# A change to a kernel

A Trainium2 kernel in Tile. Each change is traced through the code before it is run; then its result is given, and at the end why.

## The inputs

From the reference program:

~~~python
D_MODEL = 2048
BATCH = 1
SEQ = 256
DEPTH = 1
GRID_W = 64
N_MEM = 256
NA_HEADS = 8
NA_HEAD_DIM = 128
NA_MAX_ROWS = 8
NA_COLS = 16
RET_HEADS = 8
RET_QK_DIM = 128
RET_V_DIM = 256
RET_CHUNK = 128
ROPE_BASE = 10000.0
XA_HEADS = 4
XA_HEAD_DIM = 256
D_FF = 4 * D_MODEL
N_BRANCH = 3
EPS = 1e-6
NA_W = NA_HEADS * NA_HEAD_DIM
RET_QK_W = RET_HEADS * RET_QK_DIM
RET_V_W = RET_HEADS * RET_V_DIM
XA_W = XA_HEADS * XA_HEAD_DIM
IN_SPLITS = (NA_W, NA_W, NA_W, RET_QK_W, RET_QK_W, RET_V_W, RET_V_W, XA_W, D_MODEL, D_MODEL, D_MODEL)
D_IN = sum(IN_SPLITS)
kernel_name = 'hybrid_na_retention_memxattn_encoder'
_drawn_inputs = setup_inputs
def setup_inputs(seed: int = 0) -> dict:
    key = jax.random.key(seed)
    ks = jax.random.split(key, 24)
    f32 = jnp.float32
    def nrm(k, shape, scale):
        return jax.random.normal(k, shape, f32) * scale
    def gain(k, shape):
        return 1.0 + 0.02 * jax.random.normal(k, shape, f32)
    e = 5.0 + np.arange(RET_HEADS, dtype=np.float32)
    base_logit = jnp.asarray(np.log(np.power(2.0, e) - 1.0).astype(np.float32))
    return {
        'x': nrm(ks[0], (BATCH, SEQ, D_MODEL), 1.0),
        'mem': nrm(ks[1], (BATCH, N_MEM, D_MODEL), 1.0),
        'norm_mix_g': gain(ks[2], (DEPTH, D_MODEL)),
        'w_in': nrm(ks[3], (DEPTH, D_MODEL, D_IN), D_MODEL ** -0.5),
        'na_q_norm_g': gain(ks[4], (DEPTH, NA_HEAD_DIM)),
        'na_k_norm_g': gain(ks[5], (DEPTH, NA_HEAD_DIM)),
        'na_rpb': nrm(ks[6], (DEPTH, NA_HEADS, 2 * NA_MAX_ROWS - 1, 2 * NA_COLS - 1), 0.02),
        'ret_decay_logit_fwd': base_logit[None] + nrm(ks[7], (DEPTH, RET_HEADS), 0.01),
        'ret_decay_logit_bwd': base_logit[None] + nrm(ks[8], (DEPTH, RET_HEADS), 0.01),
        'ret_gn_g': gain(ks[9], (DEPTH, RET_V_W)),
        'mem_norm_g': gain(ks[10], (DEPTH, D_MODEL)),
        'w_mem_kv': nrm(ks[11], (DEPTH, D_MODEL, 2 * XA_W), D_MODEL ** -0.5),
        'xa_q_norm_g': gain(ks[12], (DEPTH, XA_HEAD_DIM)),
        'xa_k_norm_g': gain(ks[13], (DEPTH, XA_HEAD_DIM)),
        'w_br_na': nrm(ks[14], (DEPTH, NA_W, D_MODEL), NA_W ** -0.5),
        'w_br_ret': nrm(ks[15], (DEPTH, RET_V_W, D_MODEL), RET_V_W ** -0.5),
        'w_br_mem': nrm(ks[16], (DEPTH, XA_W, D_MODEL), XA_W ** -0.5),
        'w_out': nrm(ks[17], (DEPTH, D_MODEL, D_MODEL), D_MODEL ** -0.5),
        'norm_ffn_g': gain(ks[18], (DEPTH, D_MODEL)),
        'w_ff1': nrm(ks[19], (DEPTH, D_MODEL, D_FF), D_MODEL ** -0.5),
        'w_ff2': nrm(ks[20], (DEPTH, D_FF, D_MODEL), D_FF ** -0.5),
    }
def setup_inputs(seed=0):
    import zlib
    import numpy as np
    out = dict(_drawn_inputs(seed))
    spreads = {}
    factors = {'norm_mix_g': 3.82,
     'na_q_norm_g': 113.234,
     'na_k_norm_g': 35.403,
     'na_rpb': 200.0,
     'ret_gn_g': 22.584,
     'mem_norm_g': 21.984,
     'xa_q_norm_g': 21.981,
     'xa_k_norm_g': 8.0,
     'norm_ffn_g': 12.071}
    for name, (base, spread) in spreads.items():
        noise = np.random.default_rng([zlib.crc32(name.encode()), seed]).standard_normal(out[name].shape)
        drawn = base * np.exp(spread * noise) if base else spread * noise
        out[name] = __import__('jax').numpy.asarray(drawn.astype(out[name].dtype))
    for name, factor in factors.items():
        out[name] = (out[name] * factor).astype(out[name].dtype)
    return out
~~~

## The kernel

This version passes the check below. Parts that the changes do not touch are left out, as marked.

~~~python
import math
from contextlib import ExitStack
import numpy as np
from numpy.lib.stride_tricks import sliding_window_view
import concourse.bass as bass
import concourse.tile as tile
from concourse import mybir
from concourse.masks import make_identity
from concourse._compat import with_exitstack
F32 = mybir.dt.float32
F32R = mybir.dt.float32r
AF = mybir.ActivationFunctionType
ALU = mybir.AluOpType
AX = mybir.AxisListType
P = 128
D = 2048
S = 256
NT = S // P
KT = D // P
CW = 512
UK = 2
DFF = 4 * D
GRID_W = 64
NA_H, NA_D = 8, 128
RET_H, RET_QK, RET_V = 8, 128, 256
XA_H, XA_D = 4, 256
EPS = 1e-6
GAINS = [("g_mix", KT), ("g_ffn", KT), ("g_mem", KT), ("g_gn", KT), ("ret_logits", 2 * RET_H),
         ("gq", 1), ("gk", 1), ("gxq", 2), ("gxk", 2)]
TABLES = [("mask", S), ("cos", NT * 64), ("sin", NT * 64), ("dist_f", 3 * P), ("dist_b", 3 * P)]
class Task:
    def __init__(self, gen, after=()):
        self.gen = gen
        self.after = list(after)
        self.done = False
        self.want, self.not_before = None, 0
    def ready(self, now):
        return now >= self.not_before and all(a.done for a in self.after)
    def step(self, now):
        try:
            want = next(self.gen)
        except StopIteration:
            self.done = True
            return
        self.want, delay = want if want is not None else (None, 1)
        self.not_before = now + delay
@with_exitstack
def encoder_layer(ctx: ExitStack, tc: tile.TileContext, a, out):
    nc = tc.nc
    const = ctx.enter_context(tc.tile_pool(name="const", bufs=1))
    wp = ctx.enter_context(tc.tile_pool(name="wp", bufs=4))
    qp = ctx.enter_context(tc.tile_pool(name="qp", bufs=30))
    wk = ctx.enter_context(tc.tile_pool(name="wk", bufs=12))
    st = ctx.enter_context(tc.tile_pool(name="st", bufs=4))
    ps_m = ctx.enter_context(tc.tile_pool(name="ps_m", bufs=2, space=bass.MemoryType.PSUM))
    ps_t = ctx.enter_context(tc.tile_pool(name="ps_t", bufs=2, space=bass.MemoryType.PSUM))
    ps_s = ctx.enter_context(tc.tile_pool(name="ps_s", bufs=2, space=bass.MemoryType.PSUM))
    f = lambda t: t.bitcast(F32)
    def load_pack(name, parts, after=None):
        t = const.tile([P, sum(w for _, w in parts)], F32, name=f"c_{name}")
        if after is not None:
# ... lines 62 to 68 left out
    cst = load_pack("gains", GAINS)
    warm = const.tile([P, 1], F32, name="warm")
    nc.vector.memset(warm, 0.0)
    nc.scalar.activation(warm, warm, AF.Copy)
    def split(hi, lo, src, scale=None):
        if scale is None:
            nc.scalar.activation(hi, src, AF.Copy)
            nc.vector.tensor_tensor(lo, src, f(hi), op=ALU.subtract)
        else:
            nc.scalar.activation(hi, src, AF.Copy, scale=scale)
            nc.vector.scalar_tensor_tensor(lo, src, scale, f(hi), op0=ALU.mult, op1=ALU.subtract)
    def mm3(o, lh, ll, rh, rl, start, stop):
        nc.tensor.matmul(o, lhsT=lh, rhs=rh, start=start, stop=False)
        nc.tensor.matmul(o, lhsT=lh, rhs=rl, start=False, stop=False)
        nc.tensor.matmul(o, lhsT=ll, rhs=rh, start=False, stop=stop)
    def t2(name, dt=F32):
        return wk.tile([P, NT, S], dt, name=name, tag="t2")
    def t2f(name):
        return t2(name).rearrange("p t s -> p (t s)")
    def quad(name, dt=F32R):
        return qp.tile([P, 4, S], dt, name=name, tag="quad")
    def quad_f(name):
        return quad(name, F32).rearrange("p a s -> p (a s)").rearrange("p (t c) -> p t c", t=NT)
    class Lhs:
        def __init__(self, name):
            self.name, self.q = name, {}
        def quads(self, i):
            if i not in self.q:
                self.q[i] = [quad(f"{self.name}{i}_{x}") for x in ("hi", "lo")]
            return self.q[i]
# ... lines 99 to 111 stand in the diff
        u = st.tile([P, 8], F32, name="rs_u")
        y0 = st.tile([P, 8], F32, name="rs_y0")
        t = st.tile([P, 8], F32, name="rs_t")
        y = st.tile([P, 8], F32, name="rs_y") if dst is None else dst
        nc.gpsimd.tensor_scalar(u[:, :n], ss, 1.0 / count, EPS, op0=ALU.mult, op1=ALU.add)
        nc.gpsimd.tensor_tensor(y0[:, :n], u[:, :n], neg_half[:, :n], op=ALU.pow)
        nc.vector.tensor_tensor(t[:, :n], y0[:, :n], y0[:, :n], op=ALU.mult)
        nc.vector.tensor_tensor(t[:, :n], t[:, :n], u[:, :n], op=ALU.mult)
        nc.vector.tensor_scalar(t[:, :n], t[:, :n], -0.5, 1.5, op0=ALU.mult, op1=ALU.add)
        nc.vector.tensor_tensor(y[:, :n], y0[:, :n], t[:, :n], op=ALU.mult)
        return y
    hT = Lhs("hT")
    r_x = const.tile([P, 8], F32, name="r_x")
    r_m = const.tile([P, 8], F32, name="r_m")
    def load_T(src, k0, n=UK):
        xt = t2("xt_in")
        for j in range(0, UK, n):
            nc.sync.dma_start(xt[:, j:j + n, :], src[:, k0 + j:k0 + j + n, :])
        return xt
    def split_T(dst, xt, g, k0):
        for j in range(UK):
            split(*dst.at(k0 + j), xt[:, j, :], g[:, k0 + j:k0 + j + 1])
    def stats_task(src, dst):
        nh = D // CW
        ss = const.tile([P, NT, nh], F32, name=f"ss_{src.tensor.name}")
        for h in range(nh):
            for t in range(NT):
                xx = wk.tile([P, CW], F32, name="x_in", bufs=1)
                nc.sync.dma_start(xx, src[t * P:(t + 1) * P, h * CW:(h + 1) * CW])
                yield
                nc.scalar.activation(xx, xx, AF.Square, accum_out=ss[:, t, h:h + 1])
        s2 = st.tile([P, NT], F32, name="s2")
        nc.vector.tensor_reduce(s2, ss, axis=AX.X, op=ALU.add)
        rsqrt_mean(s2, NT, D, dst)
    tasks = []
    def spawn(gen, after=()):
        t = Task(gen, after)
        tasks.append(t)
        return t
    def run_tasks(now, n=2):
        given = set()
        for t in list(tasks):
            if n == 0:
                break
            if t.ready(now) and t.want not in given:
                if t.want is not None:
                    given.add(t.want)
                t.step(now)
                n -= 1
# ... lines 161 to 179 stand in the diff
        for j, s in enumerate(parts(i)):
            nc.sync.dma_start(raw[:, s], w[u][:, s])
# ... lines 182 to 189 stand in the diff
        raw = raws.pop(i)
        hi = wp.tile([P, UK, CW], F32R, name="w_hi")
        lo = wp.tile([P, UK, CW], F32R, name="w_lo")
        for s in parts(i):
# ... lines 194 to 222 stand in the diff
    def transposes(src, blocks):
        pt = ps_t.tile([P, 4, P], F32, name="pt")
        for j, b in enumerate(blocks):
            nc.tensor.transpose(pt[:, j, :], src[:, b * P:(b + 1) * P], ident)
        return pt
    def new_T(name):
        return [quad(f"{name}_{x}") for x in ("hi", "lo")]
    def normed_T(acc, r, width, gains, dstT):
        nh = CW // width
        raw = []
        for t in range(NT):
            q = t2f("qraw")
            nc.scalar.activation(q, acc[t], AF.Copy)
            raw.append(q)
        def go():
            yield None, 1 if len(units_done) > KT else 5
            ssq = st.tile([P, NT, 4], F32, name="ssq")
            for t in range(NT):
                sq = t2f("junk")
                nc.scalar.activation(sq, raw[t], AF.Square, scale=r[:, t:t + 1])
                nc.vector.tensor_reduce(ssq[:, t, :nh], sq.rearrange("p (h d) -> p h d", h=nh), axis=AX.X, op=ALU.add)
                yield
            ssv = ssq[:, :, :nh] if nh == 4 else ssq[:, :, 0:nh]
            if nh == 4:
                y = rsqrt_mean(ssq.rearrange("p t h -> p (t h)"), NT * nh, width)
                ys = [y[:, t * nh:(t + 1) * nh] for t in range(NT)]
            else:
                ys = []
                for t in range(NT):
                    ys.append(rsqrt_mean(ssv[:, t, :], nh, width))
            for t in range(NT):
                nc.vector.tensor_scalar_mul(ys[t][:, :nh], ys[t][:, :nh], r[:, t:t + 1])
                rv = raw[t].rearrange("p (h d) -> p h d", h=nh)
                nc.vector.tensor_tensor(
                    rv, rv, ys[t][:, :nh].unsqueeze(2).broadcast_to([P, nh, width]), op=ALU.mult)
            yield "pt", 4
            for t in range(NT):
                pt = transposes(raw[t], range(4))
                for js, g in gains:
                    split(dstT[0][:, js, t * P:(t + 1) * P], dstT[1][:, js, t * P:(t + 1) * P],
                          pt[:, js, :], g)
                if t == 0:
                    yield "pt", 1
        return go()
    def new_v():
        return [quad(f"v_{x}").rearrange("p a s -> p (a s)").rearrange("p (t c) -> p t c", t=NT)
                for x in ("hi", "lo")]
    def evac_v(acc, r, v):
        for t in range(NT):
            split(v[0][:, t, :], v[1][:, t, :], acc[t], r[:, t:t + 1])
    def transposed_split(e):
        pt = ps_t.tile([P, 2, S], F32, name="pt")
        for qt in range(NT):
            for kt in range(NT):
                nc.tensor.transpose(pt[:, kt, qt * P:(qt + 1) * P], e[:, qt, kt * P:(kt + 1) * P], ident)
        pT = [t2(f"pT_{x}", F32R) for x in ("hi", "lo")]
        split(pT[0], pT[1], pt)
        return pT
    def softmax_rows(e, src, m):
        nm = st.tile([P, 1], F32, name="nm")
        nc.vector.tensor_scalar_mul(nm, m, -1.0)
        sm = st.tile([P, 1], F32, name="sm", bufs=8)
        nc.scalar.activation(e, src, AF.Exp, bias=nm, accum_out=sm)
        ri = st.tile([P, 1], F32, name="ri")
        nc.vector.reciprocal(ri, sm)
        nc.vector.tensor_scalar_mul(e, e, ri)
    na_env = {}
    def na_head(h, qkT, j, v, hv, oT):
        bias = t2("na_bias")
        nc.gpsimd.dma_start(bias, a["rpb"][h])
        yield None, 2
        nc.vector.tensor_tensor(bias, bias, cst["mask"].unsqueeze(1).broadcast_to([P, NT, S]), op=ALU.add)
        yield "ps", 2
        s = ps_s.tile([P, NT, S], F32, name="ps")
        for qt in range(NT):
            q = slice(qt * P, (qt + 1) * P)
            mm3(s[:, qt, :], qkT[0][:, j, q], qkT[1][:, j, q], qkT[0][:, 2 + j, :], qkT[1][:, 2 + j, :], True, True)
# ... lines 300 to 309 left out
        o = ps_s.tile([P, NT, S], F32, name="ps")
        for kt in range(NT):
# ... lines 312 to 316 left out
        s = ps_s.tile([P, NT, S], F32, name="ps")
# ... lines 318 to 330 left out
        o = ps_s.tile([P, NT, S], F32, name="ps")
# ... lines 332 to 337 left out
    def decay_task():
# ... lines 339 to 342 left out
        V = nc.vector
        V.scalar_tensor_tensor(ax, x, -1.0, x, op0=ALU.mult, op1=ALU.max)
        nc.scalar.activation(z, ax, AF.Exp, scale=-1.0)
        V.tensor_scalar(p_, z, 2.0, None, op0=ALU.add)
        V.reciprocal(p_, p_)
        V.tensor_tensor(s_, z, p_, op=ALU.mult)
        V.tensor_tensor(q, s_, s_, op=ALU.mult)
# ... lines 350 to 353 left out
        V.scalar_tensor_tensor(p_, p_, 1.0, s_, op0=ALU.add, op1=ALU.mult)
        V.tensor_scalar(lg, x, 0.0, None, op0=ALU.min)
# ... lines 356 to 367 left out
    def ret_qk(acc, dstT):
        rot = []
        for t in range(NT):
# ... lines 371 to 373 left out
            cos, sin = cst["cos"][:, t], cst["sin"][:, t]
# ... lines 375 to 377 left out
            nc.vector.scalar_tensor_tensor(
                q.rearrange("p (n d) -> p n d", d=64), acc[t].rearrange("p (n d) -> p n d", d=64),
                rt, cos.unsqueeze(1).broadcast_to([P, 8, 64]), op0=ALU.mult, op1=ALU.mult)
            nc.vector.scalar_tensor_tensor(bv[:, :, 0, :], av[:, :, 1, :], rt, sb4, op0=ALU.mult, op1=ALU.mult)
            nc.vector.scalar_tensor_tensor(bv[:, :, 1, :], av[:, :, 0, :], rt, sb4, op0=ALU.mult, op1=ALU.mult)
            qv = q.rearrange("p (n x d) -> p n x d", x=2, d=64)
            nc.vector.tensor_tensor(qv[:, :, 0, :], qv[:, :, 0, :], bv[:, :, 0, :], op=ALU.subtract)
            nc.vector.tensor_tensor(qv[:, :, 1, :], qv[:, :, 1, :], bv[:, :, 1, :], op=ALU.add)
            rot.append(q)
        def go():
            for t in range(NT):
                yield "pt", 2 - t
                pt = transposes(rot[t], range(4))
                split(dstT[0][:, :, t * P:(t + 1) * P], dstT[1][:, :, t * P:(t + 1) * P], pt)
        return go()
    def ret_head(h, j, qkT, v, gs, oT):
        Fd = na_env["Fd"]
        yield "ps", 2
        s = ps_s.tile([P, NT, S], F32, name="ps")
        for kt in range(NT):
            k = slice(kt * P, (kt + 1) * P)
            mm3(s[:, kt, :], qkT[0][:, 2 + j, k], qkT[1][:, 2 + j, k], qkT[0][:, j, :], qkT[1][:, j, :], True, True)
        pr = t2("pr")
        for kt in range(NT):
            nc.vector.tensor_tensor(pr[:, kt, :], s[:, kt, :], Fd[h][:, P * (1 - kt):P * (1 - kt) + S], op=ALU.mult)
        prT = [t2(f"prT_{x}", F32R) for x in ("hi", "lo")]
        split(prT[0], prT[1], pr)
        yield "ps", 2
        o = ps_s.tile([P, NT, S], F32, name="ps")
        c = slice(j * RET_V, (j + 1) * RET_V)
        for qt in range(NT):
            q = slice(qt * P, (qt + 1) * P)
            for kt in range(NT):
                mm3(o[:, qt, :], prT[0][:, kt, q], prT[1][:, kt, q], v[0][:, kt, c], v[1][:, kt, c],
                    kt == 0, kt == NT - 1)
# ... lines 413 to 417 left out
        rstd = rsqrt_mean(mv[:, :, 1], NT, 1)
        z = t2("z")
        for qt in range(NT):
            nc.vector.tensor_scalar(z[:, qt, :], o[:, qt, :], mv[:, qt, 0:1], rstd[:, qt:qt + 1],
                                    op0=ALU.subtract, op1=ALU.mult)
        nc.vector.tensor_tensor(z, z, gs[:, :, c], op=ALU.mult)
        yield "pt", 3
        pt = ps_t.tile([P, 2, S], F32, name="pt")
        for qt in range(NT):
            for et in range(2):
                nc.tensor.transpose(pt[:, et, qt * P:(qt + 1) * P], z[:, qt, et * P:(et + 1) * P], ident)
        for et in range(2):
            g = cst["g_gn"][:, 2 * h + et:2 * h + et + 1]
            split(*oT.at(2 * h + et), pt[:, et, :], g)
    def w_chunk(name, c):
        return a[name][c]
    def consts_task():
        make_identity(nc, ident)
        nc.vector.tensor_scalar_mul(cst["gq"], cst["gq"], NA_D ** -0.5)
        nc.vector.tensor_scalar_mul(cst["gxq"], cst["gxq"], XA_D ** -0.5)
        yield None, 14
        cst.update(load_pack("tables", TABLES, r_x[:, 0:1]))
        for n in ("cos", "sin"):
            cst[n] = cst[n].rearrange("p (t d) -> p t d", t=NT)
    spawn(consts_task())
    spawn(stats_task(a["x"], r_x))
    memT = Lhs("memT")
    def mem_task():
        xt = []
        for k in range(0, KT + 2 * UK, UK):
            if k < KT:
                xt.append(load_T(a["memT"], k))
# ... lines 450 to 457 stand in the diff
        wi[0] += 1
        return w_chunk("w_in", c)
    for g in range(2):
        st_g = {"tasks": [], "T": []}
        def done_qk(acc, st_g=st_g):
            T = new_T("na_qkT")
            st_g["T"].append(T)
            st_g["tasks"].append(spawn(normed_T(acc, r_x, NA_D, [
                (slice(0, 2), cst["gq"][:, 0:1]), (slice(2, 4), cst["gk"][:, 0:1])], T)))
        def done_v(acc, st_g=st_g, g=g):
            v = new_v()
            evac_v(acc, r_x, v)
            for hh in range(4):
                spawn(na_head(4 * g + hh, st_g["T"][hh // 2], hh % 2, v, hh, env["oT_na"]),
                      [st_g["tasks"][hh // 2]])
        chunk(win(), hT, KT, done_qk)
        chunk(win(), hT, KT, done_qk)
        chunk(win(), hT, KT, done_v)
    for g in range(2):
        st_g = {}
        def done_k(acc, st_g=st_g):
            st_g["k"] = new_T("xa_kT")
            st_g["tk"] = spawn(normed_T(acc, r_m, XA_D, [
                (slice(dt, 4, 2), cst["gxk"][:, dt:dt + 1]) for dt in range(2)], st_g["k"]))
        def done_v(acc, st_g=st_g):
            st_g["v"] = new_v()
            evac_v(acc, r_m, st_g["v"])
        def done_q(acc, st_g=st_g, g=g):
            st_g["q"] = new_T("xa_qT")
            tq = spawn(normed_T(acc, r_x, XA_D, [
                (slice(dt, 4, 2), cst["gxq"][:, dt:dt + 1]) for dt in range(2)], st_g["q"]))
            for j in range(2):
                spawn(xa_head(2 * g + j, st_g["q"], st_g["k"], st_g["v"], j, env["oT_mem"]), [tq, st_g["tk"]])
        chunk(w_chunk("w_mem_kv", 2 * g), memT, KT, done_k)
        chunk(w_chunk("w_mem_kv", 2 * g + 1), memT, KT, done_v)
        chunk(win(), hT, KT, done_q)
    def branch(wname, oT_key, nkt, first, last):
        for c in range(4):
            gate = {}
            def done_gate(acc, gate=gate):
                sg = quad_f("sg")
                for t in range(NT):
                    nc.scalar.activation(sg[:, t, :], acc[t], AF.Sigmoid, scale=r_x[:, t:t + 1])
                gate["sg"] = sg
            def done_br(acc, gate=gate, c=c):
                if first:
                    env["merged", c] = quad_f("merged")
                m = env["merged", c]
                for t in range(NT):
                    if first:
                        nc.vector.tensor_tensor(m[:, t, :], acc[t], gate["sg"][:, t, :], op=ALU.mult)
                    else:
                        tmp = t2f("junk")
                        nc.vector.tensor_tensor(tmp, acc[t], gate["sg"][:, t, :], op=ALU.mult)
                        nc.vector.tensor_tensor(m[:, t, :], m[:, t, :], tmp, op=ALU.add)
                if last:
                    def go():
                        for t in range(NT):
                            yield "pt", 2 - t
                            pt = transposes(m[:, t, :], range(4))
                            split(*env["mT"].at(4 * c, 4, slice(t * P, (t + 1) * P)), pt)
                    spawn(go())
            chunk(win(), hT, KT, done_gate)
            chunk(w_chunk(wname, c), env[oT_key], nkt, done_br)
    branch("w_br_na", "oT_na", 8, True, False)
    branch("w_br_mem", "oT_mem", 8, False, False)
    for g in range(4):
        st_g = {}
        def done_qk(acc, st_g=st_g):
            st_g["T"] = new_T("ret_qkT")
            st_g["t"] = spawn(ret_qk(acc, st_g["T"]))
        def done_v(acc, st_g=st_g):
            st_g["v"] = new_v()
            evac_v(acc, r_x, st_g["v"])
        def done_g(acc, st_g=st_g, g=g):
            gs = quad_f("gs")
            for t in range(NT):
                nc.scalar.activation(gs[:, t, :], acc[t], AF.Sigmoid, scale=r_x[:, t:t + 1])
                nc.vector.scalar_tensor_tensor(gs[:, t, :], acc[t], r_x[:, t:t + 1], gs[:, t, :],
                                               op0=ALU.mult, op1=ALU.mult)
            for j in range(2):
                spawn(ret_head(2 * g + j, j, st_g["T"], st_g["v"], gs, env["oT_ret"]), [st_g["t"]])
        chunk(win(), hT, KT, done_qk)
        chunk(win(), hT, KT, done_v)
# ... lines 542 to 548 stand in the diff
            for t in range(NT):
                nc.vector.tensor_tensor(x1[:, t, :], acc[t], x1[:, t, :], op=ALU.add)
            def go():
                for t in range(NT):
                    junk = t2f("junk")
                    nc.scalar.activation(junk, x1[:, t, :], AF.Square, accum_out=ss2[:, t, c:c + 1])
# ... lines 555 to 562 stand in the diff
                    for t in range(NT):
                        for j in range(2):
                            k = 4 * c + 2 * jj + j
# ... lines 566 to 604 stand in the diff
            do_split(i)
# ... lines 606 to 611 stand in the diff
            spawn(mem_task())
        if i == 100:
            spawn(decay_task())
        if i == u_out - 4:
            for c in range(4):
                env["x1", c] = quad_f("x1")
                nc.gpsimd.dma_start(env["x1", c],
                                    a["x"][:, c * CW:(c + 1) * CW].rearrange("(t p) d -> p t d", p=P))
        do_mm(i)
        units_done.append(i)
        run_tasks(i)
    i = n_units
    while tasks:
        run_tasks(i)
        i += 1
def _cols():
    na_w, rq_w, rv_w, xa_w = NA_H * NA_D, RET_H * RET_QK, RET_H * RET_V, XA_H * XA_D
    o = np.cumsum([0, na_w, na_w, na_w, rq_w, rq_w, rv_w, rv_w, xa_w, D, D, D])
    na_q, na_k, na_v, rq, rk, rv, rg, xq, g_na, g_ret, g_mem = o[:11]
    out = []
    def add(s, n):
        out.append(np.arange(s, s + n))
    for g in range(2):
        for p in range(2):
            h = 4 * g + 2 * p
            add(na_q + h * NA_D, 2 * NA_D)
            add(na_k + h * NA_D, 2 * NA_D)
        add(na_v + 4 * g * NA_D, 4 * NA_D)
    add(xq, xa_w)
    add(g_na, D)
    add(g_mem, D)
    for g in range(4):
        add(rq + 2 * g * RET_QK, 2 * RET_QK)
        add(rk + 2 * g * RET_QK, 2 * RET_QK)
        add(rv + 2 * g * RET_V, 2 * RET_V)
        add(rg + 2 * g * RET_V, 2 * RET_V)
    add(g_ret, D)
    return np.concatenate(out)
def _mem_cols():
    xa_w = XA_H * XA_D
    out = []
    for g in range(2):
        for s in (0, xa_w):
            out.append(np.arange(s + g * CW, s + (g + 1) * CW))
    return np.concatenate(out)
def _tiles(w, split_rows=1, uk=UK, cw=CW):
    k, n = w.shape
    kk = k // split_rows
    w = w.reshape(split_rows, kk // (uk * P), uk, P, n // cw, cw)
    w = w.transpose(0, 4, 1, 3, 2, 5)
    return np.ascontiguousarray(w).reshape(split_rows * (n // cw), kk // (uk * P), P, uk * cw)
def kernel(**inputs):
# ... lines 664 to 668 left out
    half = RET_QK // 2
    inv = np.power(f32(10000.0), -np.arange(half, dtype=f32) / f32(half))
    ang = np.arange(S, dtype=f32)[:, None] * inv[None, :]
    tok = lambda t: np.ascontiguousarray(t.reshape(NT, P, -1).transpose(1, 0, 2))
    colT = lambda t: np.ascontiguousarray(t.reshape(-1, P).T)
    xT = lambda t: np.ascontiguousarray(t.T.reshape(KT, P, S).transpose(1, 0, 2))
    c = np.arange(GRID_W)
    cs = np.clip(c - 8, 0, GRID_W - 16)
    ok = (c[None, :] >= cs[:, None]) & (c[None, :] < cs[:, None] + 16)
    mask = np.where(ok, f32(0), f32(-1e30))
    dist = np.arange(3 * P, dtype=f32)[None, :] - P - np.arange(P, dtype=f32)[:, None]
    rpb = sliding_window_view(
        np.pad(v["na_rpb"][0][:, 4:11], ((0, 0), (0, 0), (GRID_W - 16, GRID_W - 16))),
        GRID_W, axis=-1)[:, :, ::-1, :]
    bias = np.stack([rpb[:, 3 - r:7 - r].transpose(0, 2, 1, 3) for r in range(S // GRID_W)], axis=1)
    bias = bias.reshape(NA_H, NT, P, S).transpose(0, 2, 1, 3)
    arrays = {
        "x": v["x"][0], "mem": v["mem"][0],
        "xT": xT(v["x"][0]), "memT": xT(v["mem"][0]),
        "w_in": _tiles(v["w_in"][0][:, _cols()]),
# ... lines 689 to 695 stand in the diff
        "gxq": colT(v["xa_q_norm_g"][0]), "gxk": colT(v["xa_k_norm_g"][0]),
        "rpb": bias,
        "ret_logits": np.broadcast_to(
            np.concatenate([v["ret_decay_logit_fwd"][0], v["ret_decay_logit_bwd"][0]]), (P, 2 * RET_H)),
        "cos": tok(np.cos(ang).astype(f32)), "sin": tok(np.sin(ang).astype(f32)),
        "mask": np.tile(mask, (2, 4)),
        "dist_f": np.maximum(dist, f32(0)), "dist_b": np.maximum(-dist, f32(0)),
    }
    for name, parts in (("gains", GAINS), ("tables", TABLES)):
        arrays[name] = np.concatenate([arrays.pop(n).reshape(P, w) for n, w in parts], axis=1)
    arrays = {k: np.ascontiguousarray(x) for k, x in arrays.items()}
    nc = _bacc.Bacc("TRN2", target_bir_lowering=False, num_devices=1)
    aps = {k: nc.dram_tensor(f"in_{k}", x.shape, F32, kind="ExternalInput").ap() for k, x in arrays.items()}
    out = nc.dram_tensor("out_dram", (S, D), F32, kind="ExternalOutput").ap()
    with _tile.TileContext(nc) as tc:
        encoder_layer(tc, aps, out)
    r = _run(nc, [{f"in_{k}": x for k, x in arrays.items()}], core_ids=[0])
    return r.results[0]["out_dram"].reshape(1, S, D)
~~~

## The check

Each version is built for the chip and then run in the instruction-level simulator with its race detector on. The run must end, and the outputs must be finite and agree with the reference within bounds. A version can fail by a data race, a semaphore race, a deadlock, NaN or inf, wrong values, a read of memory that it has not written, or a refusal by the build. The simulator fills memory that was never written with NaN and refuses most reads of bytes that still belong to an earlier tile. Tile gives a tile its slot at its first write; tiles of one tag take their slots in the order in which the code first writes them, while other ready work may be reordered; a deadlock over slots is found when the kernel is built.

## Change 1, to the kernel above

~~~diff
--- before.py
+++ after.py
@@ -99,13 +99,6 @@
         def at(self, k, n=None, tok=slice(None)):
             ks = k % 4 if n is None else slice(k % 4, k % 4 + n)
             return [t[:, ks, tok] for t in self.quads(k // 4)]
-    class Rhs:
-        def __init__(self, name):
-            self.name, self.q = name, {}
-        def at(self, k):
-            if k // 2 not in self.q:
-                self.q[k // 2] = quad(f"{self.name}{k // 2}")
-            return self.q[k // 2][:, k % 2 * 2:k % 2 * 2 + 2, :]
     neg_half = const.tile([P, 8], F32, name="neg_half")
     nc.vector.memset(neg_half, -0.5)
     def rsqrt_mean(ss, n, count, dst=None):
@@ -161,19 +154,21 @@
                 if t.done:
                     tasks.remove(t)
     units = []
-    def chunk(w, x, nkt, done):
-        uk = UK if isinstance(x, Lhs) else 2 * UK
-        nu = nkt // uk
+    def chunk(w, x, nkt, done, to=None):
+        nu = nkt // UK
         state = {}
         for u in range(nu):
-            units.append((w, u, x, u * uk, u == 0, u == nu - 1, done, state))
+            (units if to is None else to).append((w, u, x, u * UK, u == 0, u == nu - 1, done, state))
+    class Product:
+        def __init__(self, mm, acts):
+            self.mm, self.acts = mm, acts
     units_done = []
     raws, splits, x_in = {}, {}, []
     def parts(i):
         n = 2 if i == 0 else 1
         return [slice(j * UK * CW // n, (j + 1) * UK * CW // n) for j in range(n)]
     def issue(i):
-        if i >= len(units):
+        if i >= len(units) or isinstance(units[i], Product):
             return
         w, u = units[i][0], units[i][1]
         raw = wp.tile([P, UK * CW], F32, name="raw", bufs=5)
@@ -182,8 +177,13 @@
             if j == 0 and i < KT // UK:
                 x_in.append(load_T(a["xT"], i * UK, 1 if i == 0 else UK))
         raws[i] = raw
+    def split_w(raw):
+        hi = wp.tile([P, UK, CW], F32R, name="w_hi")
+        lo = wp.tile([P, UK, CW], F32R, name="w_lo")
+        split(hi.rearrange("p k c -> p (k c)"), lo.rearrange("p k c -> p (k c)"), raw)
+        return hi, lo
     def do_split(i):
-        if i >= len(units):
+        if i >= len(units) or isinstance(units[i], Product):
             return
         if i < KT // UK:
             split_T(hT, x_in.pop(0), cst["g_mix"], i * UK)
@@ -194,29 +194,18 @@
             split(hi.rearrange("p k c -> p (k c)")[:, s], lo.rearrange("p k c -> p (k c)")[:, s], raw[:, s])
         splits[i] = (hi, lo)
     def do_mm(i):
+        if isinstance(units[i], Product):
+            units[i].mm()
+            return
         _, _, x, k0, first, last, done, state = units[i]
         if first:
             state["acc"] = [ps_m.tile([P, CW], F32, name=f"acc{t}") for t in range(NT)]
         hi, lo = splits.pop(i)
-        if isinstance(x, Lhs):
-            kts = [(k, t) for k in range(UK) for t in range(NT)]
-            for k, t in (sorted(kts, key=lambda kt: kt[1]) if last else kts):
-                mm3(state["acc"][t], *x.at(k0 + k, tok=slice(t * P, (t + 1) * P)),
-                    hi[:, k, :], lo[:, k, :],
-                    first and k == 0, last and k == UK - 1)
-        else:
-            for b in range(2):
-                acc = state["acc"][b].rearrange("p (x s) -> p x s", x=2)
-                for k in range(2 * UK):
-                    c = (k % 2) * S + b * P
-                    wh, wl = (t[:, k // 2, c:c + P] for t in (hi, lo))
-                    xs = x.at(k0 + k)
-                    end = last and k == 2 * UK - 1
-                    if end:
-                        nc.tensor.matmul(acc[:, 0, :], lhsT=wl, rhs=xs[:, 0, :], start=False, stop=False)
-                    nc.tensor.matmul(acc, lhsT=wh, rhs=xs, start=first and k == 0, stop=end)
-                    if not end:
-                        nc.tensor.matmul(acc[:, 0, :], lhsT=wl, rhs=xs[:, 0, :], start=False, stop=False)
+        kts = [(k, t) for k in range(UK) for t in range(NT)]
+        for k, t in (sorted(kts, key=lambda kt: kt[1]) if first or last else kts):
+            mm3(state["acc"][t], *x.at(k0 + k, tok=slice(t * P, (t + 1) * P)),
+                hi[:, k, :], lo[:, k, :],
+                first and k == 0, last and k == UK - 1)
         if last:
             done(state["acc"])
     ident = const.tile([P, P], F32, name="ident")
@@ -450,8 +439,8 @@
             if k >= 2 * UK:
                 split_T(memT, xt.pop(0), cst["g_mem"], k - 2 * UK)
             yield
-    env = {n: Lhs(n) for n in ("oT_na", "oT_mem", "oT_ret", "mT", "fT0", "fT1", "fT2", "fT3")}
-    env["h2T"] = Rhs("h2T")
+    NPAIR = DFF // (2 * CW)
+    env = {n: Lhs(n) for n in ["oT_na", "oT_mem", "oT_ret", "mT", "h2T"] + [f"fT{p}" for p in range(NPAIR)]}
     wi = [0]
     def win():
         c = wi[0]
@@ -542,7 +531,43 @@
         chunk(win(), hT, KT, done_g)
     branch("w_br_ret", "oT_ret", 16, False, True)
     ss2 = const.tile([P, NT, 4], F32, name="ss2")
-    r2 = const.tile([P, NT], F32, name="r2")
+    r2 = const.tile([P, 8], F32, name="r2")
+    forms = {}
+    def forms_task():
+        for n in ("A11", "A12", "A22", "S1", "S2", "S3", "S4"):
+            forms[n] = [quad(f"h2_{n}_{x}").rearrange("p a s -> p (a s)").rearrange("p (k s) -> p k s", s=P)
+                        for x in ("hi", "lo")]
+        def put(n, k, src):
+            split(*[t[:, k:k + 2, :] for t in forms[n]], src)
+        for b in range(4):
+            y = []
+            for half in range(2):
+                k = 8 * half + 2 * b
+                xn = t2("xn")
+                for t in range(NT):
+                    nc.scalar.activation(xn[:, t, :], env["x1", k // 4][:, t, (k % 4) * P:(k % 4 + 2) * P], AF.Copy,
+                                         scale=r2[:, t:t + 1])
+                yield "pt", 1
+                pt = ps_t.tile([P, 2, S], F32, name="pt")
+                for t in range(NT):
+                    for j in range(2):
+                        nc.tensor.transpose(pt[:, j, t * P:(t + 1) * P], xn[:, t, j * P:(j + 1) * P], ident)
+                yy = t2("h2y")
+                for j in range(2):
+                    nc.scalar.activation(yy[:, j, :], pt[:, j, :], AF.Copy, scale=cst["g_ffn"][:, k + j:k + j + 1])
+                y.append(yy)
+            a11, a21 = (y[0][:, :, t * P:(t + 1) * P] for t in range(NT))
+            a12, a22 = (y[1][:, :, t * P:(t + 1) * P] for t in range(NT))
+            for n, x in (("A11", a11), ("A12", a12), ("A22", a22)):
+                put(n, 2 * b, x)
+            s12, s34 = (t2(n).rearrange("p a s -> p (a s)").rearrange("p (f k s) -> p f k s", f=2, k=2)
+                        for n in ("s12", "s34"))
+            V = nc.vector
+            for o, x0, x1, op in ((s12[:, 0], a22, a21, ALU.subtract), (s12[:, 1], a11, s12[:, 0], ALU.subtract),
+                                  (s34[:, 0], a11, a21, ALU.add), (s34[:, 1], a12, s12[:, 1], ALU.subtract)):
+                V.tensor_tensor(o, x0, x1, op=op)
+            for n, x in (("S1", s12[:, 0]), ("S2", s12[:, 1]), ("S3", s34[:, 0]), ("S4", s34[:, 1])):
+                put(n, 2 * b, x)
     for c in range(4):
         def done_o(acc, c=c):
             x1 = env["x1", c]
@@ -555,8 +580,7 @@
                 if c == 3:
                     s = st.tile([P, NT], F32, name="s2")
                     nc.vector.tensor_reduce(s, ss2, axis=AX.X, op=ALU.add)
-                    nc.vector.tensor_scalar(s, s, 1.0 / D, EPS, op0=ALU.mult, op1=ALU.add)
-                    nc.vector.reciprocal(r2, s)
+                    rsqrt_mean(s, NT, D, r2)
                 for jj in range(2):
                     yield "pt", 2 - jj
                     pt = ps_t.tile([P, 2, S], F32, name="pt")
@@ -566,39 +590,162 @@
                             nc.tensor.transpose(pt[:, j, t * P:(t + 1) * P], x1[:, t, (k % 4) * P:(k % 4 + 1) * P], ident)
                     for j in range(2):
                         k = 4 * c + 2 * jj + j
-                        hl = env["h2T"].at(k)
-                        split(hl[:, 0, :], hl[:, 1, :], pt[:, j, :], cst["g_ffn"][:, k:k + 1])
+                        split(*env["h2T"].at(k), pt[:, j, :], cst["g_ffn"][:, k:k + 1])
+                if c == 3:
+                    spawn(forms_task())
             spawn(go())
         chunk(w_chunk("w_out", c), env["mT"], KT, done_o)
-    NQ = 4
-    for qd in range(NQ):
-        for c in range(8):
-            def done_f1(acc, c=c, qd=qd):
-                y = t2("ff1")
-                for b in range(2):
-                    ab = acc[b].rearrange("p (x s) -> p x s", x=2)
-                    nc.scalar.activation(y[:, b, :], ab[:, 1, :], AF.Copy)
-                    nc.vector.tensor_tensor(y[:, b, :], ab[:, 0, :], y[:, b, :], op=ALU.add)
-                nc.vector.scalar_tensor_tensor(y, y, 0.0, y, op0=ALU.max, op1=ALU.mult)
-                split(*env[f"fT{qd}"].at(2 * c, 2), y)
-            chunk(w_chunk("w_ff1", qd * 8 + c), env["h2T"], KT, done_f1)
+    def put_f(p, c, t, y, pt):
+        for j in range(4):
+            nc.tensor.transpose(pt[:, j, :], y[:, j * P:(j + 1) * P], ident)
+        split(*env[f"fT{p}"].at(4 * c, 4, slice(t * P, (t + 1) * P)), pt)
+    for c in range(2):
+        def done_f1(acc, c=c):
+            ys = []
+            for t in range(NT):
+                y = t2f("ff1")
+                nc.scalar.activation(y, acc[t], AF.Relu, scale=r2[:, t:t + 1])
+                ys.append(y)
+            def go():
+                for t in range(NT):
+                    nc.scalar.activation(ys[t], ys[t], AF.Square)
+                for t in range(NT):
+                    yield "pt", 1
+                    put_f(0, c, t, ys[t], ps_t.tile([P, 4, P], F32, name="pt"))
+            spawn(go())
+        chunk(w_chunk("w_ff1", c), env["h2T"], KT, done_f1)
+    ff2 = []
+    for p in range(NPAIR):
         for c in range(4):
-            def done_f2(acc, c=c, qd=qd):
+            def done_f2(acc, c=c, p=p):
                 x1 = env["x1", c]
                 for t in range(NT):
-                    last = qd == NQ - 1
+                    last = p == NPAIR - 1
                     n = 2 if last and c == 3 and t == NT - 1 else 1
                     for b in range(n):
                         bs = slice(b * CW // n, (b + 1) * CW // n)
-                        nc.vector.scalar_tensor_tensor(x1[:, t, bs], acc[t][:, bs], r2[:, t:t + 1], x1[:, t, bs],
-                                                       op0=ALU.mult, op1=ALU.add)
+                        nc.vector.tensor_tensor(x1[:, t, bs], acc[t][:, bs], x1[:, t, bs], op=ALU.add)
                         if last:
                             nc.sync.dma_start(out[t * P:(t + 1) * P, c * CW + bs.start:c * CW + bs.stop],
                                               x1[:, t, bs])
-            chunk(w_chunk("w_ff2", qd * 4 + c), env[f"fT{qd}"], KT, done_f2)
+            chunk(w_chunk("w_ff2", p * 4 + c), env[f"fT{p}"], 8, done_f2, ff2)
+    ring, bank = {}, {}
+    def open_rings():
+        for n in ("b1", "b2"):
+            ring[n] = [quad(f"{n}_{i}", F32).rearrange("p a s -> p (a s)") for i in range(2)]
+    def open_banks():
+        for n, pool, kw in (("X", ps_s, dict(name="ps")), ("M3", ps_s, dict(name="ps")), ("M5", ps_t, dict(name="pt")),
+                            ("M7", ps_t, dict(name="pt")), ("M6", ps_m, dict(name="acc0")),
+                            ("M4", ps_m, dict(name="acc1"))):
+            bank[n] = pool.tile([P, CW], F32, **kw)
+    def product(b, form, k, hl, start, stop):
+        hi, lo = hl
+        ah, al = forms[form]
+        for j in range(UK):
+            mm3(bank[b], ah[:, UK * k + j, :], al[:, UK * k + j, :], hi[:, j, :], lo[:, j, :],
+                start and j == 0, stop and j == UK - 1)
+    L_SPLIT, L_LOAD = 3, 5
+    def seven(p, out_units):
+        w1, w2 = w_chunk("w_ff1", 2 * p), w_chunk("w_ff1", 2 * p + 1)
+        V = nc.vector
+        e = {}
+        NK = 4
+        def raw_load(key, src):
+            e[key] = wp.tile([P, UK * CW], F32, name="raw", bufs=5)
+            nc.sync.dma_start(e[key], src)
+        def ring_load(n, k, src):
+            if not ring:
+                open_rings()
+            nc.sync.dma_start(ring[n][k % 2], src)
+        def ring_add(n, k, src):
+            nc.gpsimd.dma_start(ring[n][k % 2], src, accum_op=ALU.add)
+        def do(key, raw, add=None):
+            if add is not None:
+                V.tensor_tensor(raw, raw, add, op=ALU.add)
+            e[key] = split_w(raw)
+        def m1(k):
+            def mm():
+                if not bank:
+                    open_banks()
+                product("X", "A11", k, e.pop(("s1", k)), k == 0, k == NK - 1)
+                if k == NK - 1:
+                    e["m1"] = t2f("m1")
+                    nc.scalar.activation(e["m1"], bank["X"], AF.Copy)
+            return Product(mm, [(L_LOAD, lambda: raw_load(("r1", k), w1[k])),
+                                (L_SPLIT, lambda: do(("s1", k), e.pop(("r1", k))))])
+        def m2(k):
+            def mm():
+                product("X", "A12", k, e.pop(("s2", k)), k == 0, k == NK - 1)
+                if k == NK - 1:
+                    y = e["c11"] = e["m1"]
+                    V.tensor_tensor(y, bank["X"], y, op=ALU.add)
+            return Product(mm, [(L_LOAD, lambda: raw_load(("r21", k), w1[NK + k])),
+                                (L_SPLIT, lambda: do(("s2", k), e[("r21", k)]))])
+        def m3(k):
+            def mm():
+                product("M3", "S4", k, e.pop(("s3", k)), k == 0, k == NK - 1)
+            return Product(mm, [(8, lambda: ring_load("b2", k, w2[NK + k])),
+                                (L_SPLIT, lambda: do(("s3", k), ring["b2"][k % 2]))])
+        def m5(k):
+            def mm():
+                product("M5", "S1", k, e.pop(("s5", k)), k == 0, k == NK - 1)
+            return Product(mm, [(12, lambda: ring_load("b1", k, w1[k])),
+                                (9, lambda: ring_add("b1", k, w2[k])),
+                                (L_SPLIT, lambda: do(("s5", k), ring["b1"][k % 2]))])
+        def m6(k):
+            def pre():
+                do(("s6", k), ring["b1"][k % 2], ring["b2"][k % 2])
+                ring_add("b2", k, w2[k])
+            def mm():
+                product("M6", "S2", k, e.pop(("s6", k)), k == 0, k == NK - 1)
+                if k == NK - 1:
+                    e["u2"] = t2f("u2")
+                    V.tensor_tensor(e["u2"], bank["M6"], e["m1"], op=ALU.subtract)
+                    e["c12"] = t2f("c12")
+                    V.tensor_tensor(e["c12"], bank["M5"], e["u2"], op=ALU.add)
+                    V.tensor_tensor(e["c12"], bank["M3"], e["c12"], op=ALU.add)
+            return Product(mm, [(L_SPLIT, pre)])
+        def m4(k):
+            def mm():
+                product("M4", "A22", k, e.pop(("s4", k)), k == 0, k == NK - 1)
+            return Product(mm, [(L_SPLIT, lambda: do(("s4", k), ring["b1"][k % 2], e.pop(("r21", k))))])
+        def m7(k):
+            def mm():
+                product("M7", "S3", k, e.pop(("s7", k)), k == 0, k == NK - 1)
+                if k == NK - 1:
+                    u3 = e["u2"]
+                    V.tensor_tensor(u3, u3, bank["M7"], op=ALU.subtract)
+                    e["c22"] = t2f("c22")
+                    V.tensor_tensor(e["c22"], bank["M5"], u3, op=ALU.add)
+                    V.tensor_tensor(u3, bank["M4"], u3, op=ALU.add)
+                    e["c21"] = u3
+                    spawn(out_task())
+            return Product(mm, [(L_SPLIT, lambda: do(("s7", k), ring["b2"][k % 2]))])
+        def out_task():
+            for n, scale in (("c11", 1.0), ("c12", 1.0), ("c21", 1.0), ("c22", -1.0)):
+                nc.scalar.activation(e[n], e[n], AF.Relu, scale=scale)
+                nc.scalar.activation(e[n], e[n], AF.Square)
+            for n, c, t, b in (("c11", 0, 0, "M6"), ("c12", 1, 0, "M3"), ("c21", 0, 1, "M7"), ("c22", 1, 1, "M5")):
+                yield None, 1
+                put_f(p, c, t, e[n], bank[b].rearrange("p (j s) -> p j s", j=4))
+        out_units += [m1(k) for k in range(NK)]
+        for k in range(NK):
+            out_units += [m3(k), m5(k)] + ([m7(k - 1)] if k else []) + [m6(k), m2(k), m4(k)]
+        out_units.append(m7(NK - 1))
+    LAG = 5
+    for p in range(1, NPAIR):
+        sv = []
+        seven(p, sv)
+        n = 16 - (LAG if p == 1 else 0)
+        for i, x in enumerate(sv):
+            units.append(x)
+            for _ in range((i + 1) * n // len(sv) - i * n // len(sv)):
+                units.append(ff2.pop(0))
+    units.extend(ff2)
     LOADS, SPLITS = 4, 2
     n_units = len(units)
-    u_out = n_units - 256 - 32
+    u_out = next(i for i, u in enumerate(units) if u[2] is env["mT"])
+    LEAD = 12
     for i in range(LOADS):
         issue(i)
         if i < SPLITS:
@@ -606,6 +753,11 @@
     for i in range(n_units):
         issue(i + LOADS)
         do_split(i + SPLITS)
+        for j in range(i, min(i + LEAD + 1, n_units)):
+            if isinstance(units[j], Product):
+                for lead, fn in units[j].acts:
+                    if lead == j - i:
+                        fn()
         if i == 20:
             spawn(stats_task(a["mem"], r_m))
         if i == 28:
@@ -689,7 +841,7 @@
         "w_mem_kv": _tiles(v["w_mem_kv"][0][:, _mem_cols()]),
         "w_br_na": _tiles(v["w_br_na"][0]), "w_br_mem": _tiles(v["w_br_mem"][0]),
         "w_br_ret": _tiles(v["w_br_ret"][0]), "w_out": _tiles(v["w_out"][0]),
-        "w_ff1": _tiles(v["w_ff1"][0], 1, 2 * UK, CW // 2), "w_ff2": _tiles(v["w_ff2"][0], 4),
+        "w_ff1": _tiles(v["w_ff1"][0]), "w_ff2": _tiles(v["w_ff2"][0], 8),
         "g_mix": colT(v["norm_mix_g"][0]), "g_mem": colT(v["mem_norm_g"][0]), "g_ffn": colT(v["norm_ffn_g"][0]),
         "g_gn": colT(v["ret_gn_g"][0]),
         "gq": colT(v["na_q_norm_g"][0]), "gk": colT(v["na_k_norm_g"][0]),
~~~

### Trace

**Step 1. The diff, in order.**
- `Rhs` goes; `h2T` becomes an `Lhs`. `do_mm` loses its weight-stationary branch.
- `chunk` gains `to`; every unit is `UK`=2 k-tiles. `Product` units are skipped by `issue` and `do_split`.
- `split_w` adds another writer of tags `w_hi`/`w_lo`.
- `forms_task`: 14 quads (A11, A12, A22, S1..S4, hi and lo), t2 tiles `xn`, `h2y`, `s12`, `s34`, tag `pt`.
- `r2` is [P,8] and holds an rsqrt; `go` at c=3 spawns `forms_task`.
- ff1 for pair 0 is direct; ff2 has 8 row groups; pairs 1..7 use `seven`, with rings b1/b2 (4 quads) and six held PSUM banks.
- Units interleave; acts run at leads up to 12. Host tilings change.

**Step 2. Is the algebra right?** The forms are S1=A22-A21, S2=A11-S1, S3=A11+A21, S4=A12-S2. The ring gives T1=B11+B12 (load `w1[k]`, add `w2[k]`), T2=T1+B22, T3=B22+B12 (`ring_add("b2", k, w2[k])` after b1 took b2), T4=T2+B21.
- u2 = M6-M1. M5+u2 = A11B12+A11B22-A22B22+A21B22. Adding M3 = (A12-A11+A22-A21)B22 leaves A11B12+A12B22 = C12.
- u3 = u2-M7 = A21B11-A22(B11+B12+B22). M4+u3 = A21B11+A22B21 = C21.
- M5+u3 = -(A21B12+A22B22), and c22 is taken with `scale` -1.0 in Relu.
- C11 = M1+M2. `y = e["c11"] = e["m1"]` overwrites m1 at m2(3), sv index 25; m6(3), index 24, has already read it.

All four blocks come out right.

**Step 3. Layouts.** `_tiles(w_ff1)` gives [16, 8, P, 1024]; `w1[0..3]` are rows 0..1023 (B11), `w1[4+k]` is B21. `product` uses k-tiles `UK*k+j`, 0..7. In the forms, k=8*half+2b picks x1 columns (k%4)*128, 256 wide, and g_ffn columns k, k+1; `put` stores k-tiles 2b, 2b+1. `_tiles(w_ff2, 8)` gives index p*4+c with 4 units, and `chunk(..., 8, ...)` has 4. `put_f` fills `at(4*c, 4, tok)` with [P,4,128]. The scale is rsqrt before Relu and Square, replacing 1/mean after them; `done_f2` drops `r2` to match. Consistent.

**Step 4. Are the forms written before a product reads them?** Let i0 be the last w_out unit. `go` steps at i0, i0+2, i0+3, then spawns. `forms_task` starts at i0+4 and resumes i0+5..i0+12, ahead of later tasks for "pt". The first m1 is i0+17. h2T k-tiles 14, 15 appear at i0+3 and are first read at i0+8. x1 is first changed by `done_f2`, whose first unit is i0+20, so the forms read the unmodified x1. The ff1 c=0 task gets "pt" at i0+13 and 14, c=1 at i0+17 and 18. fT0 k-tiles 0, 1 are read at i0+20. Every read follows its write.

**Step 5. Quad slots, 30.** x1 4, h2T 8, forms 14 make 26 once mT (read last at i0) is gone. b1_0 is first written at i0+11 (m5(0) at i0+23, lead 12): 27. fT0's first two: 29. b2_0 at i0+14: 30. fT0's second two at i0+17 need h2T slots, whose last readers are at or before i0+16. After that: 4+14+4 rings+4 fT0+4 fT1 = 30. Does fT2 overflow? It is first written after m7(3) of p=2; that sv popped 16 ff2 units, the first five finishing p=0, so fT0 is gone and the total is 30 again. Pairs 3..7 repeat this. Every needed release belongs to earlier code, so no cycle forms.

**Step 6. Ring reuse.** With 28 sv entries, position = base + idx + floor(idx*n/28).
- b1, k=2: n=11 puts m5(2) at base+22, load at base+10; m4(0) is at base+11, split at base+8. n=16: load at 13, split at 9.
- b1, k=3: n=11: load 18, m4(1) split 16; n=16: 22 against 19.
- b2, k=2: n=11: m3(2) at base+20, load at 12; m7(0) at base+15, split at 12. Same iteration. Does the load come first? `for j in range(i, ...)` ascends, so j-i=3 runs before j-i=8. n=16: load 15, split 14.
- Next pair, n=11: b1_0 loads at base+34 against m4(2)'s split at base+24; b1_1 at base+42 against m4(3)'s at base+33. b2_0 loads at base+37 against m7(2)'s at base+29.

Within a slot: load, accumulate, split s5, then `pre`, then m4. The accumulate reads its destination, and the Trainium skill's DMA page says to wait for the earlier DMA's semaphore and that accumulation belongs on the GpSimd path; `ring_add` is `nc.gpsimd.dma_start`, and Tile makes the waits from these overlapping accesses.

**Step 7. raw, w_hi, w_lo, t2.** Products split at lead 3 before `do_mm(i)`: units i..i+3 are live, four hi and four lo, equal to `bufs=4`; ff2 units split at lead 2, fewer. raw: at i0+12 units 14, 15, 16 are live before `do_split` drops 14, then r1(0) enters: 3. The m2 block is held until m4's split, about five trips, beside one or two ff2 raws; five suffice. t2: the forms hold about six (two `h2y`, s12, s34, `xn`), ff1 at most four; later m1, u2, c12, c22. Twelve suffice.

**Step 8. PSUM.** ps_s 2, ps_t 2, acc0 2, acc1 2: eight banks. `open_banks` is called at i0+17, but slots come at first write: M5 at i0+23, M7 at i0+32, after the c=1 task's `pt` at i0+17 and 18. No later code takes a `pt` tile, since `out_task` writes into `bank[b]`. M6 takes one acc0 slot and M4 one acc1; ff2 keeps the others, with one chunk open at a time.

Do the output transposes cut an open group? They run at i7+1..i7+4 on M6, M3, M7, M5; the next m1(0) is i7+2 on X, and m3(0) is i7+8. Each bank has one group open at a time, so the zero-region warning in the Trainium skill's PSUM page (a first matmul clears the bank's bits) has nothing to hit. In bank X, m1 is evacuated at k=3 before m2(0) starts. For `first`, sorting by t still puts start on k=0.

**Step 9. Legality.** Each VectorE operation has at most one PSUM input (`bank["M5"]` with `u3`, and so on). Ring DMAs stay F32, with no cast. Transposes are F32 into F32. GpSimd touches no PSUM. `u_out` stops at the first mT unit, before any Product is indexed. In SBUF no pool or tag grows.

**Step 10. The tail.** 11+6*16 = 107 of 128 ff2 units are popped; 21 remain, five of p=6 then 16 of p=7. fT7 is written at i7+1..i7+4, where i7+1 is the ff2 unit popped after m7(3); its first read is i7+7. `last` is p==7, which writes `out`.

**Step 11. Weighing.** No fault was found. What remains is rounding: the seven-product form adds cancellation, but all its terms keep the three-product split and F32 sums, so growth should be a small factor. The riskiest new access is the b2 load at base+12 sharing an iteration with m7(0)'s split; the ascending `for j in range(i, min(i + LEAD + 1, n_units))` closes it. The quad count of exactly 30 is next, closed by `LAG = 5` against 16 units per pair. The version is expected to pass.

Verdict before the run: it passes the check (chance of passing: 84 in 100).

### Result

The version passed the check.

## Why change 1 passed

A near version read memory that it had not written, or went out of bounds:

~~~text
RuntimeError: Attempt to read data for sbuf tensor h2_A11_hi_9473 (id: 1725) accessed memory that's potentially conflicting with
  - oT_ret1_lo_6276 (line 89, id: 1181)
~~~

From that version to this one (the hunks that bear on the fault; 3 others are left out):

~~~diff
--- before.py
+++ after.py
@@ -548,5 +548,5 @@
                     nc.scalar.activation(xn[:, t, :], env["x1", k // 4][:, t, (k % 4) * P:(k % 4 + 2) * P], AF.Copy,
                                          scale=r2[:, t:t + 1])
-                yield "pt", 2
+                yield "pt", 1
                 pt = ps_t.tile([P, 2, S], F32, name="pt")
                 for t in range(NT):
@@ -561,5 +561,4 @@
             for n, x in (("A11", a11), ("A12", a12), ("A22", a22)):
                 put(n, 2 * b, x)
-            yield
             s12, s34 = (t2(n).rearrange("p a s -> p (a s)").rearrange("p (f k s) -> p f k s", f=2, k=2)
                         for n in ("s12", "s34"))
@@ -570,5 +569,4 @@
             for n, x in (("S1", s12[:, 0]), ("S2", s12[:, 1]), ("S3", s34[:, 0]), ("S4", s34[:, 1])):
                 put(n, 2 * b, x)
-            yield
     for c in range(4):
         def done_o(acc, c=c):
@@ -595,5 +593,4 @@
                         split(*env["h2T"].at(k), pt[:, j, :], cst["g_ffn"][:, k:k + 1])
                 if c == 3:
-                    yield None, 4
                     spawn(forms_task())
             spawn(go())
~~~

The fragile place is `forms_task`, whose tiles are read by products issued from `do_mm`, not by a waiting task. The rule is in the code: the main loop runs `do_mm(i)` before `run_tasks(i)`, and nothing makes a `Product` wait for the task, so only the yield delays put a write ahead of its read.

Let i0 be the last w_out unit. Here `go` spawns the task at i0+3. With `yield "pt", 1` as its only yield, it steps at i0+4 and resumes at i0+5 to i0+12, writing A11 for b = 0..3 at i0+6, 8, 10 and 12. The products m1(0) to m1(3) stand at i0+17, 18, 19 and 21.

The near version had `yield None, 4` before the spawn, `yield "pt", 2`, and two bare `yield`s per b. Its task first steps at i0+8. The b=0 `put` runs at i0+12, and the b=1 `put` only in `run_tasks(i0+18)`, after m1(1) in `do_mm(i0+18)` has read k-tiles 2 and 3. By then `h2_A11_hi` has its slot, but those bytes are still `oT_ret1_lo`'s, the pair that the message names. That m1(1) is the reader is likely; the message names no instruction.

The trace in hindsight. The forecast was right. Step 4 decided it: `forms_task` resumes i0+5..i0+12 and the first m1 is i0+17, which recounts exactly. Ring positions in step 6, the 107 of 128 pops in step 10 and the 30 quads in step 5 also recount. 

Step 11 named the b2 load in the same trip as m7(0)'s split as the riskiest access, though the near run shows that step 4's timing was the one that broke. Step 7 partly rested on estimates ("about six", "about five trips"). The pass settles its slot counts, step 8's PSUM banks and step 11's rounding doubt; the kernel was not run on a chip.

To carry over. When a delayed task writes tiles that separately scheduled units read with no declared dependency, count the loop index of every partial write against its first read. A tile's slot may already be taken while its later parts still hold the earlier tile's bytes.
